# A change to a kernel

A Trainium2 kernel in Tile. Each change is traced through the code before it is run; then its result is given, and at the end why.

## The inputs

From the reference program:

~~~python
D_MODEL = 2048
BATCH = 1
SEQ = 256
DEPTH = 2
GRID_W = 64
CTX_LEN = 256
EPS = 1e-6
NA_HEADS = 16
NA_HEAD_DIM = 128
NA_WIDTH = NA_HEADS * NA_HEAD_DIM
NA_KH = 8
NA_KW = 16
SSD_HEAD_DIM = 64
SSD_WIDTH = D_MODEL
SSD_HEADS = SSD_WIDTH // SSD_HEAD_DIM
SSD_GROUPS = 8
SSD_HPG = SSD_HEADS // SSD_GROUPS
SSD_STATE = 128
SSD_CONV = 5
SSD_CHUNK = 128
SSD_XBC = SSD_WIDTH + 2 * SSD_GROUPS * SSD_STATE
SC_WIDTH = D_MODEL
SC_CONV = 3
MIX_WIDTH = NA_WIDTH + SSD_WIDTH
COL_Q = 0
COL_GATE_A = COL_Q + NA_WIDTH
COL_Z = COL_GATE_A + NA_WIDTH
COL_K = COL_Z + SSD_WIDTH
COL_V = COL_K + NA_WIDTH
COL_XBC = COL_V + NA_WIDTH
COL_DT = COL_XBC + SSD_XBC
EVEN_IN = COL_DT + 2 * SSD_HEADS
ODD_IN = 4 * SC_WIDTH
N_EVEN = (DEPTH + 1) // 2
N_ODD = DEPTH // 2
kernel_name = 'hybrid_natten_ssd_shortconv_dit'
_drawn_inputs = setup_inputs
def setup_inputs(seed: int = 0) -> dict:
    key = jax.random.key(seed)
    ks = jax.random.split(key, 21)
    nrm = jax.random.normal
    dt0 = jnp.exp(jax.random.uniform(ks[11], (N_EVEN, 2, SSD_HEADS), minval=float(np.log(1e-3)), maxval=float(np.log(1e-1))))
    return {
        'x': nrm(ks[0], (BATCH, SEQ, D_MODEL), jnp.float32),
        'c': nrm(ks[1], (BATCH, D_MODEL), jnp.float32),
        'ctx': nrm(ks[2], (BATCH, CTX_LEN, D_MODEL), jnp.float32),
        'c_ctx': nrm(ks[3], (D_MODEL,), jnp.float32),
        'ada_w': nrm(ks[4], (DEPTH, D_MODEL, 3 * D_MODEL), jnp.float32) * (0.5 * D_MODEL ** -0.5),
        'ada_b': nrm(ks[5], (DEPTH, 3 * D_MODEL), jnp.float32) * 0.02,
        'norm_g': 1.0 + 0.05 * nrm(ks[6], (DEPTH, D_MODEL), jnp.float32),
        'na_ssd_w_in': nrm(ks[7], (N_EVEN, D_MODEL, EVEN_IN), jnp.float32) * D_MODEL ** -0.5,
        'ssd_conv_w': nrm(ks[8], (N_EVEN, SSD_CONV, SSD_XBC), jnp.float32) * SSD_CONV ** -0.5,
        'ssd_conv_b': nrm(ks[9], (N_EVEN, SSD_XBC), jnp.float32) * 0.02,
        'ssd_a_log': jnp.log(jax.random.uniform(ks[10], (N_EVEN, 2, SSD_HEADS), minval=1.0, maxval=16.0)),
        'ssd_dt_bias': dt0 + jnp.log(-jnp.expm1(-dt0)),
        'ssd_d': 1.0 + 0.1 * nrm(ks[12], (N_EVEN, SSD_HEADS), jnp.float32),
        'ssd_norm_g': 1.0 + 0.05 * nrm(ks[13], (N_EVEN, SSD_WIDTH), jnp.float32),
        'q_norm_g': 1.0 + 0.05 * nrm(ks[14], (N_EVEN, NA_HEAD_DIM), jnp.float32),
        'k_norm_g': 1.0 + 0.05 * nrm(ks[15], (N_EVEN, NA_HEAD_DIM), jnp.float32),
        'na_rpb': nrm(ks[16], (N_EVEN, NA_HEADS, 2 * NA_KH - 1, 2 * NA_KW - 1), jnp.float32) * 0.1,
        'na_ssd_w_out': nrm(ks[17], (N_EVEN, MIX_WIDTH, D_MODEL), jnp.float32) * MIX_WIDTH ** -0.5,
        'sc_w_in': nrm(ks[18], (N_ODD, D_MODEL, ODD_IN), jnp.float32) * D_MODEL ** -0.5,
        'sc_conv_w': nrm(ks[19], (N_ODD, SC_CONV, SC_WIDTH), jnp.float32) * SC_CONV ** -0.5,
        'sc_w_out': nrm(ks[20], (N_ODD, SC_WIDTH, D_MODEL), jnp.float32) * SC_WIDTH ** -0.5,
    }
def setup_inputs(seed=0):
    import zlib
    import numpy as np
    out = dict(_drawn_inputs(seed))
    spreads = {}
    factors = {'ctx': 3.036,
     'ssd_conv_b': 8.0,
     'ssd_d': 7.602,
     'ssd_norm_g': 4.706,
     'q_norm_g': 8.0,
     'k_norm_g': 8.0,
     'na_rpb': 64.0}
    for name, (base, spread) in spreads.items():
        noise = np.random.default_rng([zlib.crc32(name.encode()), seed]).standard_normal(out[name].shape)
        drawn = base * np.exp(spread * noise) if base else spread * noise
        out[name] = jnp.asarray(drawn.astype(out[name].dtype))
    for name, factor in factors.items():
        out[name] = (out[name] * factor).astype(out[name].dtype)
    return out
~~~

## The kernel

This version passes the check below. Parts that the changes do not touch are left out, as marked.

~~~python
from collections import defaultdict, deque
from contextlib import ExitStack
import concourse.bass as bass
import concourse.tile as tile
from concourse import mybir
from concourse._compat import with_exitstack
F32 = mybir.dt.float32
F32R = mybir.dt.float32r
AF = mybir.ActivationFunctionType
ALU = mybir.AluOpType
AX = mybir.AxisListType
D = 2048
KB = 16
EPS = 1e-6
COL_Q, COL_G, COL_Z, COL_K, COL_V, COL_X = 0, 2048, 4096, 6144, 8192, 10240
# ... lines 16 to 29 left out
class Plan:
    NAMES = {"PE": "PE", "DVE": "DVE", "Activation": "ACT", "Pool": "POOL", "SP": "SP"}
# ... lines 32 to 34 left out
        self.w, self.r, self.last = defaultdict(float), defaultdict(float), defaultdict(float)
# ... lines 36 to 52 left out
        for _, c in a.ap[1:]:
# ... lines 54 to 79 left out
        return any(a.tensor.name.startswith("bank") for a in aps)
# ... lines 81 to 120 left out
def kernel_body(ctx: ExitStack, tc, x, cx, ada0, w0, adaT, w_in, w_out, sc_in, sc_out, rpb, small, const,
# ... lines 122 to 128 left out
    V, S, G, T, DMA = nc.vector, nc.scalar, nc.gpsimd, nc.tensor, nc.sync
    DMA2 = nc.scalar
    plan = Plan()
    E = plan.add
    def st(shape, tag, dt=F32, name=None):
        return sb.tile(list(shape), dt, tag=tag, name=name or tag, bufs=1)
# ... lines 135 to 137 left out
    NTMP, NHALF, NRAW, NW = 9, 8, 5, 3
    free_t = [st([128, 512], f"tmp{k}") for k in range(NTMP)]
    free_h = [st([128, 256], f"half{k}") for k in range(NHALF)]
    free_b = [pj.tile([128, 512], F32, tag=f"bank{k}", name=f"bank{k}", bufs=1) for k in range(8)]
    free_r = [st([128, 1024], f"raw{k}") for k in range(NRAW)]
    places = [st([128, 2112], f"w{k}", F32R) for k in range(NW)]
    WH = [t[:, :1024] for t in places]
    WL = [t[:, 1024:2048] for t in places]
    shifted = set()
    xrow = [st([128, D], "KT", name="x0")]
    more = [st([128, 1024], "QT", name="rawQ")]
# ... lines 149 to 164 left out
    tmp, half, raw_ = (lambda: take(free_t)), (lambda: take(free_h)), (lambda: take(free_r))
    two = lambda ap: ap.rearrange("p (a b) -> p a b", a=2)
    four = lambda ap: ap.rearrange("p (a b) -> p a b", a=4)
    def mm(o, l, r, start, stop):
        E(T.matmul(o, l, r, start=start, stop=stop, skip_group_check=True))
    def turn(o, i):
        k = i.shape[0]
        E(T.transpose(o, i, ident if k == 128 else ident[:k, :k]))
    urgent, side, back = [], [], []
    got = set()
# ... lines 175 to 177 left out
    def spawn(q, gen, tmps=0, halves=0, late=0):
        q.append(Task(gen, tmps, halves, late))
# ... lines 180 to 205 left out
        _, t, h = task.cond
# ... lines 207 to 210 left out
    def may(task, hor, isurg):
        eng, aps, nb = task.cond
# ... lines 213 to 228 left out
        if eng == "PE":
            if nb:
                rdy = max(rdy, sorted(plan.last[b.tensor.name] for b in free_b)[nb - 1])
            return rdy + (0 if isurg else 800 + task.late) <= now + 100
        if eng == "SP":
            return rdy <= max(t, now) + 200
        return t <= now + hor and rdy <= max(t, now) + 400
# ... lines 236 to 242 stand in the diff
        while again:
            again = False
            for q, hor in HOR[:2] if hold[0] else HOR:
                for task in list(q):
                    if not begin(task):
                        continue
                    if task.cond == "end":
                        sweep(q)
                        continue
                    if may(task, hor, q is urgent):
                        run(q, task)
                        if task.cond == "end":
                            sweep(q)
                        again = True
                        break
                if again:
                    break
    def force(ok, qs=(urgent, side)):
# ... lines 261 to 290 left out
    def banks(n):
        force(lambda: len(free_b) >= n)
        return [take(free_b) for _ in range(n)]
    def bank():
        return take(free_b)
    def give(pool, *bs):
        pool.extend(bs)
    W_ = lambda eng, *aps, nb=0: (eng, aps, nb)
    when = lambda f: ("if", f, 0)
# ... lines 300 to 303 left out
    P_ = lambda n: sm[:, _off[n][0]:_off[n][1]]
    C_ = lambda n: cs_[:, _coff[n][0]:_coff[n][1]]
    ident, strip, mask, mid, mhalf = C_("ident"), C_("strip"), C_("mask"), C_("mid"), C_("mhalf")
    U, ONES, L = strip[:, 0:128], strip[:, 128:256], strip[:, 256:384]
    loads, wq = deque(), deque()
    pos = dict(load=0, split=0, use=0)
    RAW, HL = {}, {}
# ... lines 311 to 321 stand in the diff
            if later and (not loads or (ngem[0] < loads[0][7] and len(RAW) - ngem[0] >= 5 - loads[0][7])):
                kind, key, w, r0, nb, c0, n = later.popleft()
                ngem[0] += 1
            elif loads:
                kind, key, w, r0, nb, c0, n, _ = loads.popleft()
            else:
                return
            raw = raw_()
            v = raw[:, :nb * n].rearrange("p (b c) -> p b c", b=nb)
            if w is ada0 or w is w0 or w is adaT:
                E(DMA.dma_start(raw, w[r0]))
            else:
                E(DMA.dma_start(v, w[r0:r0 + nb * 128, c0:c0 + n].rearrange("(b p) c -> p b c", p=128)))
            RAW[key] = (raw, v)
# ... lines 336 to 341 left out
    free_w, in_use = deque(range(NW)), deque()
    def place():
        in_use.append(free_w.popleft())
        return in_use[-1]
    def split():
        k = pos["split"]
        raw, v = RAW.pop(k)
        nb, n = v.shape[1], v.shape[2]
        w = place()
        if n == 64:
            while lows:
                low_part()
            W = WH[w].rearrange("p (b c) -> p b c", b=nb)
            E(S.copy(W[:, :, :64], v))
            E(V.tensor_tensor(out=W[:, :, 64:], in0=v, in1=W[:, :, :64].bitcast(F32), op=ALU.subtract))
            HL[k] = (W, None)
            pos["split"] += 1
            give_raw(raw)
            issue()
            return
        H, Lo = (places[w][:, 16:1040], places[w][:, 1040:2064]) if k in shifted else (WH[w], WL[w])
        H, Lo = (t[:, :nb * n].rearrange("p (b c) -> p b c", b=nb) for t in (H, Lo))
        E(S.copy(H, v))
        lows.append((k, H, Lo, v, raw))
        pos["split"] += 1
    def low_part():
        k, H, Lo, v, raw = lows.popleft()
        E(V.tensor_tensor(out=Lo, in0=v, in1=H.bitcast(F32), op=ALU.subtract))
        HL[k] = (H, Lo)
        give_raw(raw)
        issue()
# ... lines 373 to 392 stand in the diff
        lows_try()
        while free_w and pos["split"] in RAW:
            if plan.ready([RAW[pos["split"]][1]]) > max(plan.t["PE"], plan.t["ACT"]) + 300:
                return
            split()
            lows_try()
    def use(ahead=0):
        k = pos["use"] + ahead
        while pos["split"] <= k:
            while pos["split"] not in RAW:
                issue()
                if pos["split"] not in RAW:
                    force(lambda: pos["split"] in RAW, (urgent, side, back))
            split()
        while k not in HL:
            low_part()
        splits_try()
        return HL.pop(k)
    def used():
        pos["use"] += 1
        w = in_use.popleft()
        if w is not None:
            free_w.append(w)
        splits_try()
    def q_ada(j, *parts):
        for part in range(2):
# ... lines 419 to 427 left out
        nb = 1024 // nc_
# ... lines 429 to 432 left out
    def give_raw(raw):
        if raw.tensor.name not in once_names and not (started[0] and raw.tensor.name in spare_names):
            free_r.append(raw)
# ... lines 436 to 442 left out
    CX = lambda a: COL_X + a * 512
    CK, CV, CQ, CG = (lambda a: COL_K + a * 512), (lambda a: COL_V + a * 512), (lambda a: a * 512), (lambda a: COL_G + a * 512)
    cpad = st([128, KB, 32], "Btm", name="cpad")
# ... lines 446 to 448 left out
    E(V.scalar_tensor_tensor(out=cth, in0=cth, scalar=1.0, in1=sm[:, 0:32], op0=ALU.add, op1=ALU.mult))
    csil = st([128, 32], "csil")
    E(V.tensor_scalar(out=csil, in0=cth, scalar1=0.5, scalar2=None, op0=ALU.mult))
    E(V.tensor_copy(cpad[:, :, 0], csil[:, 0:16]))
    E(V.tensor_copy(cpad[:, :, 1], csil[:, 16:32]))
    def w_seg(j, *cs):
# ... lines 455 to 466 stand in the diff
    def q_w(j, i):
        key = NAMES[j][i]
        if key == "B":
# ... lines 470 to 511 left out
        for part in (1, 2, 3, 0):
# ... lines 513 to 516 left out
        E(V.tensor_scalar(out=o, in0=s, scalar1=1.0 / n, scalar2=eps, op0=ALU.mult, op1=ALU.add))
        E(G.tensor_tensor(out=o, in0=o, in1=mhalf[:, :w], op=ALU.pow))
    XS = {}
    ssq = st([128, 16], "ssq")
    def x_load(t):
        src = x if t < 2 else cx
        r0 = (t % 2) * 128
        xt = xrow[t] if t < 2 else st([128, D], ("KT", "KL")[t % 2], name=f"x{t}")
        for q in range(0, 4, 2):
            E(DMA.dma_start(xt[:, q * 512:(q + 2) * 512], src[r0:r0 + 128, q * 512:(q + 2) * 512]))
            XS[4 * t + q], XS[4 * t + q + 1] = (xt[:, p * 512:(p + 1) * 512] for p in (q, q + 1))
    x_load(0)
    x_load(1)
    issue()
    bs1 = st([128, 16], "bs1")
# ... lines 532 to 581 stand in the diff
            tt = slice(t * 128, (t + 1) * 128)
            o = ps[t][:, :H.shape[-1]]
            mm(o, actH[:, tt], H, first, False)
            mm(o, actH[:, tt], Lo, False, False)
            mm(o, actL[:, tt], H, False, last)
            pump()
    def mm_ws(ps, actH, actL, H, Lo, n, first, last):
        for b in range(H.shape[-1] // 128):
            bb = slice(b * 128, (b + 1) * 128)
# ... lines 591 to 599 left out
    def chunk(kb0, kind, ps, first, last, lhs=None):
        H, Lo = use()
        nb = H.shape[1]
# ... lines 603 to 612 left out
    def proj(nc_, kind, ps, nxt, leave=False):
        nb = 1024 // nc_
        for kb in range(0, KB, nb):
            if kb + 2 * nb >= KB:
                reserve[0] = nxt
            chunk(kb, kind, ps, kb == 0, kb + nb >= KB)
            if leave:
                free_rows[0] = kb + nb
        reserve[0] = 0
    A0 = st([128, KB, 2], "A0")
# ... lines 623 to 701 stand in the diff
    szf, gtf = sz.rearrange("p a b -> p (a b)"), gt.rearrange("p a b -> p (a b)")
    parK = [szf[:, 0:512], szf[:, 512:1024], gtf[:, 0:512], gtf[:, 512:1024]]
    parV = [Vt[:, t, :] for t in range(4)]
    def part_gen(j, key, t, o, p):
        yield when(lambda: j == 0 or ("part", j - 1, key, t) in got)
        yield W_("ACT" if j == 0 else "DVE", p)
        if j == 0:
            E(S.copy(o, p))
        else:
            E(V.tensor_tensor(out=o, in0=o, in1=p, op=ALU.add))
        give(free_b, p)
        got.add(("part", j, key, t))
    mrow, crow = drt([2, D], "mrow"), drt([2, D], "crow")
# ... lines 715 to 717 left out
    rowt = st([128, 128], "rowt")
    n_back = [0]
    def rows_out(col, dst, n=16):
        yield W_("PE", col, nb=1)
        ps = bank()
        turn(ps[:n, :128], col)
        yield W_("DVE", ps)
        E(V.tensor_copy(rowt[:n, :], ps[:n, :128]))
        give(free_b, ps)
        yield W_("AQ", rowt)
        E(DMA2.dma_start(dst, rowt[:n, :]))
# ... lines 729 to 731 left out
    def load_full():
        for c in range(2):
            full.append(st([128, D], ("KT", "KL")[c], name=f"full{c}"))
            E(DMA.dma_start(full[c], crow[c].partition_broadcast(128)))
    def dot(j, q, c):
        raw = RAW["dot", j, q][0]
        E(V.tensor_tensor_reduce(out=(csb, raw)[c], in0=raw, in1=full[c][:, (q % 2) * 1024:(q % 2) * 1024 + 1024], scale=1.0,
                                 scalar=0.0, op0=ALU.mult, op1=ALU.add, accum_out=part_[:, q // 2, c, q % 2:q % 2 + 1]))
# ... lines 740 to 743 left out
        if c and q == 3:
            k2 = slice(2 * j, 2 * j + 2)
            S_ = S0[:, k2, :]
            E(V.tensor_reduce(out=S_, in_=part_[:, 0:2], axis=AX.X, op=ALU.add))
# ... lines 748 to 755 stand in the diff
                yield W_("SP", crow, csb)
                E(DMA.dma_start(csb, crow[0, h * 1024:(h + 1) * 1024].partition_broadcast(128)))
                for m in blocks:
                    yield when(lambda: ("gem", m, h) in RAW and (n_dot[0] < plan.t["PE"] / 9600.0 - 22 or plan.ready([RAW["gem", m, h][0]]) + 1500 <= plan.t["DVE"]))
                    yield W_("DVE", RAW["gem", m, h][0], csb)
                    raw, _ = RAW.pop(("gem", m, h))
                    ngem[0] -= 1
                    n_dot[0] += 1
                    E(V.tensor_tensor_reduce(out=raw, in0=raw, in1=csb, scale=1.0, scalar=0.0, op0=ALU.mult, op1=ALU.add,
                                             accum_out=gp[:, h, m:m + 1]))
# ... lines 766 to 768 left out
            p2 = lambda lo, n: (gp[:, 0, lo:lo + n], gp[:, 1, lo:lo + n])
# ... lines 770 to 774 left out
            else:
                a, b = p2(0 if q == 0 else 48, 16)
                E(V.tensor_tensor(out=a, in0=a, in1=b, op=ALU.add))
                E(V.tensor_tensor(out=a, in0=a, in1=P_("ab0" if q == 0 else "ab1")[:, 32:48], op=ALU.add))
# ... lines 779 to 789 stand in the diff
            tt = slice(t * 128, (t + 1) * 128)
            mm(ps, hH[kb][:, tt], HLo[0][:, k], first and k == 0, False)
            mm(ps, hL[kb][:, tt], HLo[0][:, k], False, False)
            mm(ps, hH[kb][:, tt], HLo[1][:, k], False, last and k == 1)
            pump()
    xf_, yf_ = xtm.rearrange("p a b -> p (a b)"), yi.rearrange("p a b -> p (a b)")
    parX = [xf_[:, 0:512], xf_[:, 512:1024], yf_[:, 0:512], yf_[:, 512:1024]]
    pars = {"K": parK, "V": parV, "X": parX}
    def kv(j, key, t, HLo):
        ps, = [carry.pop(0)] if j == 7 and carry else banks(1)
        rows_(j, key, t, ps, HLo, j == 0 or key != "K" or t == 3, True)
        spawn(urgent, part_gen(j, key, t, pars[key][t], ps))
    def b_part(j):
        H, Lo = use()
        for k in range(2):
            mm_ws(psB0, hH[2 * j + k], hL[2 * j + k], H[:, k], Lo[:, k], 512, j == 0 and k == 0, j == 7 and k == 1)
        used()
    def x_part(j):
        near[0] = j + 1
        H, Lo = use()
        for b in range(4):
            ps, = banks(1)
            bb = slice(b * 128, (b + 1) * 128)
            for k in range(2):
                kb = 2 * j + k
                mm(ps, H[:, k, bb], hH[kb], k == 0, False)
                mm(ps, H[:, k, bb], hL[kb], False, False)
                mm(ps, Lo[:, k, bb], hH[kb], False, k == 1)
# ... lines 818 to 838 stand in the diff
        E(V.tensor_reduce(out=p2, in_=ps[:, 256:].rearrange("p (b g c) -> p b c g", b=2, c=32)[:, :, 0:2, :],
                          axis=AX.X, op=ALU.add))
        E(V.tensor_tensor(out=p2, in0=p2, in1=bc((P_("ab0") if part else bs1)[:, k2]), op=ALU.add))
# ... lines 842 to 847 stand in the diff
            hfs[kb] = tmp()
            hH[kb] = st([128, 512], f"hH{kb}", F32R, name=f"hH{kb}")
        c = slice(256 * k, 256 * k + 256)
        for o in (hH[kb], hfs[kb]):
            E(S.activation(o[:, c], xnT[kb][:, c], AF.Identity, scale=A0[:, kb, k:k + 1], bias=S0[:, kb, k:k + 1]))
    def h_low(kb):
        hL[kb] = st([128, 512], f"hL{kb}", F32R, name=f"hL{kb}")
        E(V.tensor_tensor(out=hL[kb], in0=hfs[kb], in1=hH[kb].bitcast(F32), op=ALU.subtract))
        give(free_t, hfs.pop(kb))
    def cast(i):
# ... lines 858 to 864 left out
    def block(j):
# ... lines 866 to 869 left out
        box = {}
# ... lines 871 to 881 left out
        if d2:
            dd.update({8: (n + 1, 0, 0), 10: (n + 1, 0, 1), 12: (n + 1, 1, 0), 15: (n + 1, 1, 1)})
        more_ = {10: lambda: h_low(2 * n), 14: lambda: h_low(2 * n + 1)}
        HLo = None
        for s_, (key, t) in enumerate(run_):
            if s_ in pre:
                pre[s_]()
            if s_ in (0, 4, 8, 10, 12):
                HLo = use()
            H, Lo = HLo
            first = not (s_ < 3 and carry)
            ps = None
            if key in "KVX":
                ps = carry.pop(0) if not first else bank()
# ... lines 896 to 919 left out
            if s_ in more_:
                more_[s_]()
            if s_ > 12:
                carry.append(ps)
            elif ps is not None:
# ... lines 925 to 939 stand in the diff
        if j == 7:
            static[0] = False
# ... lines 942 to 977 stand in the diff
                    if key == "Q":
                        rows_(j, key, t, psQ[t], HLo, False, j == 7)
                    else:
                        kv(j, key, t, HLo)
# ... lines 982 to 985 left out
    plan.RATE = Plan.RATE
    KT, KL = st([128, 4, 512], "KT", F32R), st([128, 4, 512], "KL", F32R)
    QT, QL = st([128, 4, 256], "QT", F32R), st([128, 4, 256], "QL", F32R)
    cwh = st([128, 160], "cwh")
    E(V.tensor_scalar(out=cwh, in0=P_("cw"), scalar1=0.5, scalar2=None, op0=ALU.mult))
    cbh = st([128, 32], "cbh")
    E(V.tensor_scalar(out=cbh, in0=P_("cb"), scalar1=0.5, scalar2=None, op0=ALU.mult))
    st([128, 48], "scwh")
    gqk = st([128, 1], "gqk")
    E(V.scalar_tensor_tensor(out=gqk, in0=P_("qg"), scalar=float(128 ** -0.5), in1=P_("kg"), op0=ALU.mult, op1=ALU.mult))
# ... lines 996 to 1120 left out
        E(DMA.dma_start(bass.AP(tensor=bf.tensor, offset=bf.offset, ap=[bf.ap[0], [304, 3], [1, 128]]), rpb[hd]))
# ... lines 1122 to 1211 left out
        E(V.tensor_tensor(out=VL, in0=vh, in1=VH.bitcast(F32), op=ALU.subtract))
# ... lines 1213 to 1224 left out
        E(V.tensor_tensor(out=rows4(o), in0=cols4(po[:, :256]), in1=rows4(o), op=ALU.add))
        give(free_b, po)
        E(V.tensor_tensor(out=o, in0=o, in1=gt[:, h, :], op=ALU.mult))
# ... lines 1228 to 1235 left out
        tt, rw = tmp(), half()
# ... lines 1237 to 1252 left out
        E(V.tensor_tensor(out=v4, in0=p4[:, :, :64], in1=v4, op=ALU.add))
        give(free_b, pt)
        E(V.tensor_tensor(out=v4, in0=v4, in1=per(rw[:, :64]), op=ALU.add))
# ... lines 1256 to 1258 left out
        E(S.activation(e, e, AF.Exp, scale=-1.0))
        yield W_("DVE", tt)
        E(V.tensor_scalar(out=s, in0=e, scalar1=2.0, scalar2=None, op0=ALU.add))
        E(V.reciprocal(s, s))
        yield W_("DVE", tt)
        E(V.tensor_tensor(out=s, in0=s, in1=e, op=ALU.mult))
        E(V.tensor_tensor(out=s2, in0=s, in1=s, op=ALU.mult))
        E(V.tensor_scalar(out=e, in0=s2, scalar1=1.0 / 17, scalar2=None, op0=ALU.mult))
# ... lines 1267 to 1270 left out
        E(V.scalar_tensor_tensor(out=e, in0=e, scalar=1.0, in1=s, op0=ALU.add, op1=ALU.mult))
        E(V.tensor_scalar(out=vf, in0=vf, scalar1=0.0, scalar2=None, op0=ALU.max))
        E(V.scalar_tensor_tensor(out=vf, in0=e, scalar=2.0, in1=vf, op0=ALU.mult, op1=ALU.add))
        E(V.scalar_tensor_tensor(out=four(s2m), in0=v4, scalar=-1.0, in1=per(rw[:, 64:128]), op0=ALU.mult, op1=ALU.mult))
# ... lines 1275 to 1287 left out
        t0 = plan.t["PE"]
# ... lines 1289 to 1295 left out
        E(V.tensor_scalar(out=ncs, in0=csl, scalar1=-1.0, scalar2=None, op0=ALU.mult))
# ... lines 1297 to 1300 left out
        E(V.tensor_tensor(out=wl[:, f], in0=wl[:, f], in1=dtm[:, 0, f], op=ALU.mult))
        E(V.tensor_tensor(out=wl[:, b], in0=wl[:, b], in1=dtm[:, 1, b], op=ALU.mult))
        E(V.tensor_tensor(out=wst, in0=wst, in1=dtm[:, 2:4, :], op=ALU.mult))
# ... lines 1304 to 1324 left out
        E(S.activation(acc_, p3, AF.Identity, bias=cbh[:, ch:ch + 1], scale=cwh[:, 64 + ch:64 + ch + 1]))
# ... lines 1326 to 1336 left out
        E(V.scalar_tensor_tensor(out=o, in0=th, scalar=1.0, in1=acc_, op0=ALU.add, op1=ALU.mult))
# ... lines 1338 to 1475 left out
        bc = lambda ap: ap.unsqueeze(1).to_broadcast([128, 2, 128])
# ... lines 1477 to 1521 left out
        py = bank()
# ... lines 1523 to 1543 left out
        E(V.tensor_tensor(out=sqs[0], in0=sqs[0], in1=sqs[1], op=ALU.add))
# ... lines 1545 to 1554 left out
        E(V.tensor_scalar(out=r2, in0=pst[:, 0:2], scalar1=1.0 / 256, scalar2=4 * EPS, op0=ALU.mult, op1=ALU.add))
# ... lines 1556 to 1774 left out
        def high(kb, tt):
            if kb not in hls:
                hls[kb] = st([128, 2, 256], f"hL{kb}", F32R, name=f"h1_{kb}")
                h1[kb] = (hls[kb][:, 0], hls[kb][:, 1])
            E(S.activation(hls[kb][:, 0, tt], late[kb][:, tt], AF.Identity, bias=S1[:, kb:kb + 1], scale=1.0))
# ... lines 1780 to 2110 left out
~~~

## The check

Each version is built for the chip and then run in the instruction-level simulator with its race detector on. The run must end, and the outputs must be finite and agree with the reference within bounds. A version can fail by a data race, a semaphore race, a deadlock, NaN or inf, wrong values, a read of memory that it has not written, or a refusal by the build. The simulator fills memory that was never written with NaN and refuses most reads of bytes that still belong to an earlier tile. Tile gives a tile its slot at its first write; tiles of one tag take their slots in the order in which the code first writes them, while other ready work may be reordered; a deadlock over slots is found when the kernel is built.

## Change 1, to the kernel above

~~~diff
--- before.py
+++ after.py
@@ -236,7 +236,6 @@
     def sweep(q):
         q[:] = [t for t in q if t.cond != "end"]
     hold = [False]
-    halfsplit = []
     def pump():
         splits_try()
         again = True
@@ -311,11 +310,17 @@
     onload = {}
     later = deque()
     DOTS = (3, 4, 5, 6, 7)
-    static = [False]
+    static = [True]
+    gate = [False]
     started = [False]
     ngem = [0]
     def issue():
         while (loads or later) and (free_r or (loads and callable(loads[0]))):
+            if loads and loads[0] is None:
+                if not gate[0]:
+                    return
+                loads.popleft()
+                continue
             if loads and callable(loads[0]):
                 loads.popleft()()
                 continue
@@ -373,20 +378,20 @@
     def lows_try():
         while lows and not hold[0] and plan.ready([lows[0][1]]) <= max(plan.t["PE"], plan.t["DVE"]) + 200:
             low_part()
-    def split_half(b):
+    def cast_half(b):
+        if not b:
+            place()
+            pos["split"] += 1
+        raw, v = RAW[0]
+        E(S.copy(WH[0].rearrange("p (b c) -> p b c", b=2)[:, b], v[:, b]))
+    def low_half0(b):
         raw, v = RAW[0]
         H, Lo = (w[0].rearrange("p (b c) -> p b c", b=2) for w in (WH, WL))
-        E(S.copy(H[:, b], v[:, b]))
-        def rest():
-            E(V.tensor_tensor(out=Lo[:, b], in0=v[:, b], in1=H[:, b].bitcast(F32), op=ALU.subtract))
-            if b:
-                RAW.pop(0)
-                place()
-                HL[0] = (H, Lo)
-                pos["split"] += 1
-                give_raw(raw)
-                issue()
-        halfsplit.append(rest)
+        E(V.tensor_tensor(out=Lo[:, b], in0=v[:, b], in1=H[:, b].bitcast(F32), op=ALU.subtract))
+        if b:
+            RAW.pop(0)
+            give_raw(raw)
+            issue()
     def splits_try():
         if hold[0] or static[0]:
             return
@@ -455,12 +460,14 @@
         for c in cs:
             weight(w0, 4 * j + (CK, CV, CQ, CX).index(c), 2, 0, 512)
     q_ada(0)
-    w_seg(0, CK, CV, CQ)
+    w_seg(0, CK, CV)
+    loads.append(None)
     loads.append(lambda: x_load(2))
+    w_seg(0, CQ)
     loads.append(lambda: x_load(3))
+    w_seg(0, CX)
     loads.append(lambda: E(DMA.dma_start(sm[:, NFIRST:], small[:, NFIRST:])))
     loads.append(lambda: E(DMA.dma_start(cs_[:, CFIRST:], const[:, CFIRST:])))
-    w_seg(0, CX)
     weight(w_in, 0, 2, COL_B, 256)
     q_ada(1)
     NAMES = {j: "KVQXB" if j == 7 else "XVQBK" if j % 2 == 0 else "KVQBX" for j in range(1, 8)}
@@ -532,50 +539,34 @@
     E(V.tensor_scalar(out=bs1, in0=P_("ab0")[:, 16:32], scalar1=1.0, scalar2=None, op0=ALU.add))
     xnT = [st([128, 512], ("Bl", "Cl")[kb] if kb < 2 else f"hL{kb}", name=f"xm{kb}") for kb in range(KB)]
     rx = st([128, 4], "rx")
-    def x_norm(t):
-        yield when(lambda: 4 * t + 3 in XS and (t < 2 or ("h", 0, 0) in got))
-        for q in range(4):
-            xt = XS[4 * t + q]
-            yield W_("ACT" if q % 2 == 0 else "DVE", xt)
-            jk = tmp()
-            if q % 2 == 0:
-                E(S.activation(jk, xt, AF.Square, accum_out=ssq[:, 4 * t + q:4 * t + q + 1]))
-            else:
-                E(V.tensor_tensor_reduce(out=jk, in0=xt, in1=xt, scale=1.0, scalar=0.0, op0=ALU.mult, op1=ALU.add,
-                                         accum_out=ssq[:, 4 * t + q:4 * t + q + 1]))
-            give(free_t, jk)
-        yield W_("DVE", ssq[:, 4 * t:4 * t + 4])
+    def square(t, q, act):
+        xt, jk, o = XS[4 * t + q], tmp(), ssq[:, 4 * t + q:4 * t + q + 1]
+        if act:
+            E(S.activation(jk, xt, AF.Square, accum_out=o))
+        else:
+            E(V.tensor_tensor_reduce(out=jk, in0=xt, in1=xt, scale=1.0, scalar=0.0, op0=ALU.mult, op1=ALU.add, accum_out=o))
+        give(free_t, jk)
+    def factor0(t):
         E(V.tensor_reduce(out=rx[:, t:t + 1], in_=ssq[:, 4 * t:4 * t + 4], axis=AX.X, op=ALU.add))
         rstd(rx[:, t:t + 1], rx[:, t:t + 1], D, EPS, 1)
-        for q in range(4):
-            xt = XS[4 * t + q]
-            yield W_("DVE" if q % 2 else "ACT", rx[:, t:t + 1])
-            if q % 2 == 0:
-                E(S.mul(xt, xt, rx[:, t:t + 1]))
-            else:
-                E(V.tensor_scalar(out=xt, in0=xt, scalar1=rx[:, t:t + 1], scalar2=None, op0=ALU.mult))
-    def x_pair(k2, ts):
-        yield W_("PE", *[XS[4 * t + k2 // 2] for t in ts], nb=1)
-        ps = bank()
-        n = 128 * len(ts)
+    def scale_x(t, q):
+        xt = XS[4 * t + q]
+        if q % 2 == 0:
+            E(S.mul(xt, xt, rx[:, t:t + 1]))
+        else:
+            E(V.tensor_scalar(out=xt, in0=xt, scalar1=rx[:, t:t + 1], scalar2=None, op0=ALU.mult))
+    xcol = lambda t, kb: XS[4 * t + kb // 4][:, (kb % 4) * 128:(kb % 4) * 128 + 128]
+    opened = {}
+    def pair_turn(k2, c):
+        ps = opened[k2, c] = bank()
         for k in range(2):
-            kb = 2 * k2 + k
-            for i, t in enumerate(ts):
-                turn(ps[:, k * n + i * 128:k * n + (i + 1) * 128], XS[4 * t + kb // 4][:, (kb % 4) * 128:(kb % 4) * 128 + 128])
-        yield W_("ACT", ps)
-        o = slice(ts[0] * 128, ts[0] * 128 + n)
-        E(S.copy(xnT[2 * k2][:, o], ps[:, 0:n]))
-        E(V.tensor_copy(xnT[2 * k2 + 1][:, o], ps[:, n:2 * n]))
-        give(free_b, ps)
-        got.update(("xm", t, k2) for t in ts)
-    def x_gen(c):
-        ts = (2 * c, 2 * c + 1)
-        for t in ts:
-            yield from x_norm(t)
-            if c:
-                yield from x_pair(0, (t,))
-        for k2 in range(c, KB // 2):
-            yield from x_pair(k2, ts)
+            for i in range(2):
+                turn(ps[:, k * 256 + i * 128:k * 256 + (i + 1) * 128], xcol(2 * c + i, 2 * k2 + k))
+    def pair_copy(k2, c, k):
+        ps, o = opened[k2, c], slice(256 * c, 256 * c + 256)
+        E((V.tensor_copy if k else S.copy)(xnT[2 * k2 + k][:, o], ps[:, 256 * k:256 * k + 256]))
+        if k:
+            give(free_b, opened.pop((k2, c)))
     hH, hL = [None] * KB, [None] * KB
     def mm_act(ps, actH, actL, H, Lo, first, last):
         for t in range(len(ps)):
@@ -623,79 +614,6 @@
     S0 = st([128, KB, 2], "S0")
     g0 = P_("g0")
     need, near = [0], [0]
-    def ada_gen():
-        bc = lambda ap: ap.unsqueeze(2).to_broadcast([128, 2, 2])
-        for j in range(2):
-            k2 = slice(2 * j, 2 * j + 2)
-            for part, dst in ((0, A0), (1, S0)):
-                ps = None
-                for q in range(4):
-                    key = ("ada", j, part, q)
-                    w_ = 2 if j == 0 else 4
-                    if q % w_ == 0:
-                        ks = [("ada", j, part, q + i) for i in range(w_)]
-                        yield when(lambda: all(k in RAW for k in ks))
-                        yield W_("PE", *[RAW[k][1] for k in ks], nb=0 if ps is not None else 1)
-                    if ps is None:
-                        ps = bank()
-                    raw, v = RAW.pop(key)
-                    for g in range(4):
-                        mm(ps[32 * g:32 * g + 32, :256], cpad[:, 4 * q + g, :], v[:, g, :], q == 0, q == 3)
-                    give_raw(raw)
-                    issue()
-                yield W_("ACT", ps)
-                Rt = half()
-                E(S.copy(Rt, ps[:, :256]))
-                yield W_("PE", Rt)
-                for b in range(2):
-                    turn(ps[:, 256 + b * 128:384 + b * 128], Rt[:, b * 128:(b + 1) * 128])
-                give(free_h, Rt)
-                yield W_("DVE", ps)
-                p2 = dst[:, k2, :]
-                E(V.tensor_reduce(out=p2, in_=ps[:, 256:].rearrange("p (b g c) -> p b c g", b=2, c=32)[:, :, 0:2, :],
-                                  axis=AX.X, op=ALU.add))
-                if part == 0:
-                    E(V.tensor_tensor(out=dst[:, k2, :], in0=p2, in1=bc(bs1[:, k2]), op=ALU.add))
-                    E(V.tensor_tensor(out=dst[:, k2, :], in0=dst[:, k2, :], in1=bc(g0[:, k2]), op=ALU.mult))
-                else:
-                    E(V.tensor_tensor(out=dst[:, k2, :], in0=p2, in1=bc(P_("ab0")[:, k2]), op=ALU.add))
-                give(free_b, ps)
-            for ts in ((0, 1), (2,), (3,)) if j == 0 else ((0, 1, 2, 3),):
-                yield when(lambda: all(("xm", t, j) in got for t in ts))
-                spans = [(k, slice(max(256 * k, 128 * ts[0]), min(256 * k + 256, 128 * ts[-1] + 128)))
-                         for k in range(2) if {2 * k, 2 * k + 1} & set(ts)]
-                o = slice(128 * ts[0], 128 * ts[-1] + 128)
-                for kb in (2 * j, 2 * j + 1):
-                    if j:
-                        yield when(lambda: near[0] >= j or plan.t["DVE"] <= plan.t["PE"] + 600)
-                    yield W_("ACT" if j >= 2 else "DVE", xnT[kb][:, o])
-                    hf = tmp()
-                    if hH[kb] is None:
-                        hH[kb] = st([128, 512], f"hH{kb}", F32R, name=f"hH{kb}")
-                    if ts == (0, 1):
-                        split_half(kb)
-                    for k, ok_ in spans:
-                        E(S.activation(hH[kb][:, ok_], xnT[kb][:, ok_], AF.Identity, scale=A0[:, kb, k:k + 1],
-                                       bias=S0[:, kb, k:k + 1]))
-                        if j >= 2:
-                            E(S.activation(hf[:, ok_], xnT[kb][:, ok_], AF.Identity, scale=A0[:, kb, k:k + 1],
-                                           bias=S0[:, kb, k:k + 1]))
-                            continue
-                        E(V.tensor_scalar(out=hf[:, ok_], in0=xnT[kb][:, ok_], scalar1=A0[:, kb, k:k + 1],
-                                          scalar2=S0[:, kb, k:k + 1], op0=ALU.mult, op1=ALU.add))
-                    if j >= 2:
-                        yield W_("DVE", hf)
-                    if hL[kb] is None:
-                        hL[kb] = st([128, 512], f"hL{kb}", F32R, name=f"hL{kb}")
-                    E(V.tensor_tensor(out=hL[kb][:, o], in0=hf[:, o], in1=hH[kb][:, o].bitcast(F32), op=ALU.subtract))
-                    give(free_t, hf)
-                    if ts == (0, 1):
-                        halfsplit.pop()()
-                if ts == (0, 1):
-                    hold[0] = False
-                    split()
-                    split()
-                got.update(("h", j, t) for t in ts)
     Bl, Cl = st([128, 2, 256], "Bl"), st([128, 2, 256], "Cl")
     bias = [st([128, 3, 256], f"bias{k}") for k in range(2)]
     statk, statq = st([128, 16], "statk"), st([128, 8], "statq")
@@ -748,8 +666,6 @@
             E(V.tensor_tensor(out=S_, in0=S_, in1=P_("ab0")[:, k2].unsqueeze(2).to_broadcast([128, 2, 2]), op=ALU.add))
     n_dot = [0]
     def gemv_gen():
-        yield from rows_out(csil, crow.rearrange("r (b c) -> (r b) c", c=128), 32)
-        got.add("crow")
         yield when(lambda: "dots" in got)
         for q, blocks in enumerate(GEM):
             for h in range(2):
@@ -779,11 +695,7 @@
                 yield from rows_out(a, in_rows(mrow[q // 2]))
             n_back[0] = (3, 11.5, 15)[q]
     spawn(back, gemv_gen())
-    hold[0] = True
-    spawn(urgent, x_gen(0), 1)
-    spawn(urgent, ada_gen(), 2, 1)
-    spawn(urgent, x_gen(1), 1)
-    psQ = None
+    psQ = psB0 = None
     def rows_(j, key, t, ps, HLo, first, last):
         for k in range(2):
             kb = 2 * j + k
@@ -818,21 +730,30 @@
                 pump()
             spawn(urgent, part_gen(j, "X", b, parX[b], ps))
         used()
-    def ada_sum(j, part):
-        ps = bank()
-        for q in range(4):
-            raw, v = RAW.pop(("ada", j, part, q))
-            for g in range(4):
-                mm(ps[32 * g:32 * g + 32, :256], cpad[:, 4 * q + g, :], v[:, g, :], q == 0, q == 3)
-            give_raw(raw)
-            issue()
+    adab = {}
+    def ada_q(j, part, q):
+        if q == 0:
+            adab[j, part] = bank()
+        ps = adab[j, part]
+        raw, v = RAW.pop(("ada", j, part, q))
+        for g in range(4):
+            mm(ps[32 * g:32 * g + 32, :256], cpad[:, 4 * q + g, :], v[:, g, :], q == 0, q == 3)
+        give_raw(raw)
+        issue()
+    def ada_copy(j, part):
+        ps = adab.pop((j, part))
         Rt = half()
         E(S.copy(Rt, ps[:, :256]))
         return j, part, ps, Rt
-    def ada_turn(j, part, ps, Rt):
+    def ada_sum(j, part):
+        for q in range(4):
+            ada_q(j, part, q)
+        return ada_copy(j, part)
+    def ada_turns(j, part, ps, Rt):
         for b in range(2):
             turn(ps[:, 256 + b * 128:384 + b * 128], Rt[:, b * 128:(b + 1) * 128])
         give(free_h, Rt)
+    def ada_out(j, part, ps, Rt):
         k2 = slice(2 * j, 2 * j + 2)
         bc = lambda ap: ap.unsqueeze(2).to_broadcast([128, 2, 2])
         p2 = (A0, S0)[part][:, k2, :]
@@ -842,6 +763,9 @@
         if not part:
             E(V.tensor_tensor(out=p2, in0=p2, in1=bc(g0[:, k2]), op=ALU.mult))
         give(free_b, ps)
+    def ada_turn(*a):
+        ada_turns(*a)
+        ada_out(*a)
     hfs = {}
     def h_act(kb, k):
         if not k:
@@ -925,15 +849,270 @@
                 o = pars[key][t]
                 E(V.tensor_tensor(out=o, in0=o, in1=ps, op=ALU.add))
                 give(free_b, ps)
+    def first():
+        nonlocal psQ, psB0
+        ev, box = [], {}
+        def at_(t, f, *a):
+            ev.append((t, len(ev), f, a))
+        def warm(n):
+            ps = bank()
+            for _ in range(n):
+                turn(ps[:, :128], ident)
+            give(free_b, ps)
+        def opened_gate():
+            gate[0] = True
+            issue()
+        def high(kb, c):
+            if hH[kb] is None:
+                hH[kb] = st([128, 512], f"hH{kb}", F32R, name=f"hH{kb}")
+            k = c.start // 256
+            E(S.activation(hH[kb][:, c], xnT[kb][:, c], AF.Identity, scale=A0[:, kb, k:k + 1], bias=S0[:, kb, k:k + 1]))
+        def rest(kb, c):
+            hf = box["hf", kb, c.start] = tmp()
+            k = c.start // 256
+            E(V.tensor_scalar(out=hf[:, c], in0=xnT[kb][:, c], scalar1=A0[:, kb, k:k + 1], scalar2=S0[:, kb, k:k + 1],
+                              op0=ALU.mult, op1=ALU.add))
+        def lows_(kb, c):
+            if hL[kb] is None:
+                hL[kb] = st([128, 512], f"hL{kb}", F32R, name=f"hL{kb}")
+            hf = box.pop(("hf", kb, c.start))
+            E(V.tensor_tensor(out=hL[kb][:, c], in0=hf[:, c], in1=hH[kb][:, c].bitcast(F32), op=ALU.subtract))
+            give(free_t, hf)
+        def weights(k):
+            HLo = use()
+            box["w", k] = HLo
+        def prod(key, t, k, term, ps, first_, last):
+            H, Lo = box["w", key]
+            tt = slice(t * 128, (t + 1) * 128)
+            mm(ps, (hH, hL, hH)[term][k][:, tt], (H, H, Lo)[term][:, k], first_, last)
+        def out_(key, t):
+            ps = box.pop((key, t))
+            E(S.copy(pars[key][t], ps))
+            give(free_b, ps)
+        def raw_turn(t):
+            ps = box["x", t] = bank()
+            for k in range(2):
+                turn(ps[:, k * 128:k * 128 + 128], xcol(t, k))
+        def r_turn(t):
+            turn(box["x", t][:, 256:384], rx[:, t:t + 1].to_broadcast([128, 128]))
+        def r_scale(t, k):
+            ps = box["x", t]
+            E(V.tensor_copy(rrow[:, t * 128 - 256:t * 128 - 128], ps[:, 256:384])) if not k else None
+            E(V.tensor_tensor(out=xnT[k][:, t * 128:t * 128 + 128], in0=ps[:, k * 128:k * 128 + 128],
+                              in1=rrow[:, t * 128 - 256:t * 128 - 128], op=ALU.mult))
+            if k:
+                give(free_b, box.pop(("x", t)))
+        rrow = half()
+        lat = slice(0, 256)
+        psQ = [bank(), bank()]
+        w3 = "KVQ"
+        for t, a, b in ((0, 5.2, 6.0), (0, 6.4, 6.65), (1, 8.0, 8.0), (1, 9.3, 9.6)):
+            q = 0 if (t, a) in ((0, 5.2), (1, 8.0)) else 2
+            at_(a, square, t, q, True)
+            at_(b, square, t, q + 1, False)
+        at_(6.5, warm, 22)
+        at_(7.4, factor0, 0)
+        at_(10.4, factor0, 1)
+        for q, t in ((1, 8.81), (0, 8.85), (3, 9.2), (2, 10.1)):
+            at_(t, scale_x, 0, q)
+        for q, t in ((0, 11.3), (1, 11.3), (3, 11.8), (2, 12.0)):
+            at_(t, scale_x, 1, q)
+        for k2, t in enumerate((12.2, 12.65, 13.7, 14.15, 15.1, 15.55, 16.75, 17.2)):
+            at_(t, pair_turn, k2, 0)
+            at_(t + 0.5, pair_copy, k2, 0, 0)
+            at_(t + 0.55, pair_copy, k2, 0, 1)
+        for q, t in enumerate((10.5, 11.8, 13.15, 14.6)):
+            at_(t, ada_q, 0, 0, q)
+        for q, t in enumerate((16.2, 17.65, 18.25, 19.5)):
+            at_(t, ada_q, 0, 1, q)
+        at_(15.15, lambda: box.update(A=ada_copy(0, 0)))
+        at_(16.0, lambda: ada_turns(*box["A"]))
+        at_(16.4, lambda: ada_out(*box["A"]))
+        at_(17.7, opened_gate)
+        at_(18.8, warm, 5)
+        at_(20.05, lambda: box.update(S=ada_copy(0, 1)))
+        at_(20.5, lambda: ada_turns(*box["S"]))
+        at_(20.75, lambda: ada_out(*box["S"]))
+        at_(20.85, cast_half, 0)
+        for kb, a, d, l in ((0, 21.4, 21.35, 22.05), (1, 22.6, 23.1, 23.5)):
+            at_(a, high, kb, lat)
+            at_(d, rest, kb, lat)
+            at_(l, lows_, kb, lat)
+        at_(22.0, cast_half, 1)
+        at_(22.45, low_half0, 0)
+        at_(23.95, low_half0, 1)
+        def k_lat(k, term):
+            for t in range(2):
+                if k == 0 and term == 0:
+                    box["K", t] = bank()
+                H, Lo = (w[0].rearrange("p (b c) -> p b c", b=2) for w in (WH, WL))
+                tt = slice(t * 128, (t + 1) * 128)
+                mm(box["K", t], (hH, hL, hH)[term][k][:, tt], (H, H, Lo)[term][:, k], k == 0 and term == 0, k == 1 and term == 2)
+        for k in range(2):
+            for term in range(3):
+                at_(22.1 + 1.5 * k + 0.5 * term, k_lat, k, term)
+        def high_terms(key, t):
+            ps = psQ[t] if key == "Q" else bank()
+            box[key, t] = ps
+            k_ = "KVQ".index(key)
+            H = WH[k_].rearrange("p (b c) -> p b c", b=2)
+            tt = slice(t * 128, (t + 1) * 128)
+            for k in range(2):
+                mm(ps, hH[k][:, tt], H[:, k], k == 0, False)
+                mm(ps, hL[k][:, tt], H[:, k], False, False)
+        def low_terms(key, t):
+            k_ = "KVQ".index(key)
+            Lo = WL[k_].rearrange("p (b c) -> p b c", b=2)
+            tt = slice(t * 128, (t + 1) * 128)
+            for k in range(2):
+                mm(box[key, t], hH[k][:, tt], Lo[:, k], False, key != "Q" and k == 1)
+            if key == "Q":
+                box.pop((key, t))
+        at_(23.2, cast, 1)
+        at_(25.4, low, 1)
+        for t in range(2):
+            at_(25.1 + 0.9 * t, high_terms, "V", t)
+            at_(26.9 + 0.45 * t, low_terms, "V", t)
+        at_(24.25, square, 2, 0, True)
+        at_(25.05, square, 2, 2, True)
+        at_(24.65, square, 2, 1, False)
+        at_(26.65, square, 2, 3, False)
+        at_(27.4, factor0, 2)
+        at_(26.0, cast, 2)
+        at_(28.5, low, 2)
+        for t in range(2):
+            at_(27.8 + 0.9 * t, high_terms, "Q", t)
+            at_(29.6 + 0.45 * t, low_terms, "Q", t)
+        at_(27.05, out_, "K", 0)
+        at_(27.6, square, 3, 0, True)
+        at_(27.75, square, 3, 1, False)
+        at_(28.5, square, 3, 2, True)
+        at_(29.3, square, 3, 3, True)
+        at_(28.05, raw_turn, 2)
+        at_(29.05, r_turn, 2)
+        at_(29.75, r_scale, 2, 0)
+        at_(30.05, r_scale, 2, 1)
+        at_(30.35, factor0, 3)
+        at_(31.0, out_, "K", 1)
+        at_(31.5, out_, "V", 0)
+        at_(31.3, raw_turn, 3)
+        at_(31.9, r_turn, 3)
+        at_(32.0, r_scale, 3, 0)
+        at_(32.3, r_scale, 3, 1)
+        for t, t0 in ((2, 30.1), (3, 32.2)):
+            c = slice(t * 128, t * 128 + 128)
+            for k in range(2):
+                at_(t0 + 0.45 * k, high, k, c)
+                at_(t0 + 0.3 + 0.65 * k, rest, k, c)
+                at_(t0 + 0.65 + 0.65 * k, lows_, k, c)
+        def all_terms(key, t):
+            high_terms(key, t)
+            low_terms(key, t)
+        def free_q():
+            free_w.append(in_use[2])
+            in_use[2] = None
+        def free_kv():
+            for k in range(3):
+                HL.pop(k, None)
+                pos["use"] += 1
+                w = in_use.popleft()
+                if w is not None:
+                    free_w.append(w)
+        at_(30.5, free_q)
+        for i, (key, t) in enumerate((("K", 2), ("V", 2), ("K", 3), ("V", 3))):
+            at_(30.6 + 1.363 * i, all_terms, key, t)
+        at_(36.0, free_kv)
+        at_(33.1, cast, 3)
+        at_(34.2, low, 3)
+        at_(34.15, out_, "V", 1)
+        at_(34.7, out_, "K", 2)
+        at_(35.25, out_, "V", 2)
+        at_(35.8, out_, "K", 3)
+        at_(36.4, out_, "V", 3)
+        at_(37.0, cast, 4)
+        at_(38.0, low, 4)
+        def x_tile(b):
+            if b == 0:
+                weights("X")
+            H, Lo = box["w", "X"]
+            ps = box["X", b] = bank()
+            bb = slice(b * 128, (b + 1) * 128)
+            for k in range(2):
+                mm(ps, H[:, k, bb], hH[k], k == 0, False)
+                mm(ps, H[:, k, bb], hL[k], False, False)
+                mm(ps, Lo[:, k, bb], hH[k], False, k == 1)
+            if b == 3:
+                used()
+        def b_tile(k):
+            nonlocal psB0
+            if k == 0:
+                weights("B")
+                psB0 = [bank(), bank()]
+            H, Lo = box["w", "B"]
+            for t in range(2):
+                tt = slice(t * 128, (t + 1) * 128)
+                mm(psB0[t], H[:, k, tt], hH[k], k == 0, False)
+                mm(psB0[t], H[:, k, tt], hL[k], False, False)
+                mm(psB0[t], Lo[:, k, tt], hH[k], False, False)
+            if k == 1:
+                used()
+        for b, t in enumerate((36.05, 37.4, 41.2, 42.6)):
+            at_(t, x_tile, b)
+            at_(t + 1.45, out_, "X", b)
+        for q, t in enumerate((35.2, 34.8, 35.7, 35.9)):
+            at_(t if q % 2 else t, scale_x, 2, q)
+        for q, t in enumerate((37.7, 36.4, 37.0, 39.3)):
+            at_(t, scale_x, 3, q)
+        for k2, t in ((1, 38.7), (2, 46.9), (3, 47.4), (4, 49.1), (5, 49.6), (6, 50.1), (7, 50.6)):
+            at_(t, pair_turn, k2, 1)
+            at_(t + 0.5, pair_copy, k2, 1, 0)
+            at_(t + 0.55, pair_copy, k2, 1, 1)
+        for q in range(4):
+            at_(39.2 + 0.5 * q, ada_q, 1, 0, q)
+            at_(44.0 + 0.5 * q, ada_q, 1, 1, q)
+        at_(41.3, lambda: box.update(A=ada_copy(1, 0)))
+        at_(42.55, lambda: ada_turns(*box["A"]))
+        at_(42.8, lambda: ada_out(*box["A"]))
+        at_(46.1, lambda: box.update(S=ada_copy(1, 1)))
+        at_(46.6, lambda: ada_turns(*box["S"]))
+        at_(46.9, lambda: ada_out(*box["S"]))
+        at_(46.05, b_tile, 0)
+        at_(47.8, b_tile, 1)
+        for i, kb in enumerate((2, 3)):
+            for k in range(2):
+                c = slice(256 * k, 256 * k + 256)
+                at_(47.6 + 1.2 * i + 0.6 * k, high, kb, c)
+                at_(47.55 + 1.7 * i + 0.45 * k, rest, kb, c)
+            for k in range(2):
+                c = slice(256 * k, 256 * k + 256)
+                at_(48.8 + 1.7 * i + 0.45 * k, lows_, kb, c)
+        at_(43.0, cast, 5)
+        at_(44.1, low, 5)
+        at_(45.0, cast, 6)
+        at_(45.4, low, 6)
+        def crow_turn():
+            ps = box["crow"] = bank()
+            turn(ps[:32, :128], csil)
+        def crow_copy():
+            ps = box.pop("crow")
+            E(V.tensor_copy(rowt[:32, :], ps[:32, :128]))
+            give(free_b, ps)
+        at_(43.95, crow_turn)
+        at_(44.5, crow_copy)
+        at_(45.9, lambda: E(DMA2.dma_start(crow.rearrange("r (b c) -> (r b) c", c=128), rowt[:32, :])))
+        for _, _, f, a in sorted(ev, key=lambda e: e[:2]):
+            f(*a)
+        give(free_h, rrow)
     for j in range(8):
         need[0] = j
+        if j == 0:
+            first()
+            continue
         if j == 1:
             plan.RATE = 360.0
             give(free_r, *more)
+            load_full()
             issue()
-            force(lambda: ("h", 1, 3) in got and all(("xm", t, 7) in got for t in (2, 3)) and not urgent, (urgent, side, back))
-            load_full()
-            static[0] = True
         if 0 < j < 7:
             block(j)
             continue
@@ -942,36 +1121,7 @@
             got.add("dots")
             got.update(("part", 6, key, t) for key in "KVX" for t in range(4))
             got.update(("h", 7, t) for t in range(4))
-        force(lambda: ("h", j, 0 if j == 0 else 3) in got, (urgent,) if j == 0 else (urgent, side))
-        if j == 0:
-            w3 = [use(k) for k in range(3)]
-            psQ = banks(2)
-            psk = banks(2)
-            for k in range(2):
-                for i, (a_, w_) in enumerate(((hH, 0), (hL, 0), (hH, 1))):
-                    for t in range(2):
-                        mm(psk[t], a_[k][:, t * 128:(t + 1) * 128], w3[0][w_][:, k], k == 0 and i == 0, k == 1 and i == 2)
-            for t in range(2):
-                spawn(urgent, part_gen(j, "K", t, parK[t], psk[t]))
-            pump()
-            for t in range(2):
-                kv(j, "V", t, w3[1])
-            for t in range(2):
-                rows_(j, "Q", t, psQ[t], w3[2], True, False)
-            for t in range(2, 4):
-                force(lambda: ("h", j, t) in got, (urgent,))
-                if t == 3:
-                    free_w.append(in_use[2])
-                    in_use[2] = None
-                    splits_try()
-                for key, k in (("K", 0), ("V", 1)):
-                    kv(j, key, t, w3[k])
-            for k in range(3):
-                used()
-            x_part(j)
-            psB0 = banks(2)
-            b_part(j)
-        else:
+        if j == 7:
             for key in "KVQ":
                 HLo = use()
                 for t in range(2 if key == "Q" else 4):
~~~

### Trace

1. The hunks, in order.
   - `halfsplit` is removed.
   - `issue()`: `static` starts True, and a `None` entry in `loads` stops `issue()` until `gate[0]`.
   - `split_half` becomes `cast_half` and `low_half0`, on `WH[0]`, `WL[0]` and `RAW[0]`.
   - Load order becomes K, V, None, x2, Q, x3, X, two constant DMAs, B, ada 1.
   - `x_norm`, `x_pair` and `x_gen` become `square`, `factor0`, `scale_x`, `pair_turn` and `pair_copy` (`ssq`, `rx`, `xnT`, banks).
   - `ada_gen` is removed; `ada_sum` and `ada_turn` are divided into parts.
   - `gemv_gen` no longer writes `crow`.
   - A new `first()` holds events `at_(time, f, ...)` for the whole of j = 0.
   - The j = 0 branch and the `force` at j = 1 go; `load_full` moves.

2. Does the gate close a loop? With the nine `free_r` tiles, the first loads are ada part 0 q0 to q3, part 1 q0 to q3 and K. Of the five `ada_q` calls at 10.5 to 16.2 the first gives a raw for V; at the other four `issue()` meets `None` and the raws stay free. `ada_q(0,1,1)` at 17.65 frees one raw; `issue()` meets `None` and returns. At 17.7 `opened_gate` runs with that raw free, pops `None`, runs `x_load(2)`, loads Q, then runs the callable `x_load(3)`. Every `pair_turn(k2, 0)` ends by 17.2, so the KT and KL slots of x0 and x1 have their last reads earlier in the code. This closes.

3. Are later raws present when cast? X and B come at 17.7. `opened_gate` at 17.7 and the frees at 23.95 and 25.4 bring ada 1 part 0; 28.5, 34.2, 38.0 and 39.2 bring part 1; 39.7 brings chunk 5 for `cast(5)` at 43.0; 40.2 brings chunk 6 for 45.0. The body of `cast` is left out, so only presence is settled.

4. Places. `cast_half(0)` takes place 0, and casts 1 and 2 would take 1 and 2. `free_q` at 30.5 frees place 2, after the Q low terms at 29.6 and 30.05. Cast 3 takes place 2. `free_kv` at 36.0 frees 0 and 1, after V for t = 3 at 34.689. `use()` for X then sees `pos["use"]` = 3. K never enters `HL`, but `HL.pop(k, None)` tolerates that. Consistent.

5. PSUM banks. `psQ` holds two throughout. One ada bank and two overlapping pair banks make five near 12.7. K t0, t1 and V t0, t1 make six at 26.0; `out_("K",0)` at 27.05 drops one before `raw_turn(2)` at 28.05. K2 at 30.6 makes six, and the count stays at six or less up to 34.7. B at 46.05 adds two after X is drained. Eight suffice. Transposes and accumulations that overlap use separate banks, and within an ada bank the copy at 15.15 precedes the turns at 16.0.

6. Slot sharing of `xm2` with `hL[2]`: reads of `xnT[2]` are at 47.55, 47.6, 48.0 and 48.2; the first `lows_(2, ...)` is at 48.8. For kb = 3 the reads end at 49.7 and the write starts at 50.5. The old tile's readers come first. `hL[0]` and `hL[1]` have tags of their own, since `xm0` and `xm1` use Bl and Cl.

7. `crow`: `turn` at 43.95, copy at 44.5, DMA at 45.9, and `load_full` only at j = 1. The write is traced before the read. `r_turn` feeds a broadcast of `rx` to PE from SBUF and writes PSUM; `r_scale` first copies it to SBUF `rrow`, so its multiply has only one PSUM input, as the Trainium skill's PSUM page requires on VectorE.

8. Latent columns of K, first trips. `k_lat(0,0)` at 22.1 reads `hH[0]` from 21.4; `k_lat(0,1)` at 22.6 reads `hL[0]` from 22.05; `k_lat(0,2)` at 23.1 reads `WL[0]` from 22.45. For k = 1 the reads are at 23.6, 24.1 and 24.6, and the writes at 22.6, 23.5 and 23.95. All six have an earlier writer for columns 0 to 255.

9. The same question for t = 2. The events are `at_(t0 + 0.45 * k, high, k, c)` and `at_(t0 + 0.65 + 0.65 * k, lows_, k, c)` with t0 = 30.1. So `high` runs at 30.1 and 30.55, `lows_` at 30.75 and 31.4. K for t = 2 is `at_(30.6 + 1.363 * i, all_terms, key, t)` with i = 0, thus 30.6. Does it read what is not yet there? `all_terms` calls `high_terms`, which emits `mm(ps, hL[k][:, tt], H[:, k], False, False)` for k = 0 and 1 with `tt` = 256 to 383.

10. Is there another writer of `hL[0][:, 256:384]`? Calls of `lows_` on kb 0 before 30.6 have `lat`, slice(0, 256), alone. `hL[kb]` comes from `st(...)` once, and the old `ada_gen` that filled the columns is removed. `h_low` allocates tiles of its own for later blocks. No printed line writes those columns earlier.

11. Could the scheduler put the write first? `for _, _, f, a in sorted(ev, ...)` calls the functions in time order, and Tile derives dependencies from that order: the matmul at 30.6 is a read, the subtract at 30.75 a later write, so the write is made to wait for the read. The times do not act as waits. The tile has its slot from the write at 22.05, so the allocator has no reason to stop it; the bytes at columns 256 to 383 are simply unwritten.

12. t = 3 repeats it in part: t0 = 32.2 gives `lows_` at 32.85 and 33.5, and K for t = 3 is at 33.326, so `hL[1][:, 384:512]` is read before 33.5. V for t = 2 at 31.963 and V for t = 3 at 34.689 come after their lows.

13. Weighing: gate, raws, places and banks hold on the counts made. The read of `hL[0]` and `hL[1]` at columns 256 to 383 by K's third tile is fixed by emission order, hence certain on every schedule. The simulator has NaN in those bytes. The origin is a read of memory never written, and that is the expected first failure.

Verdict before the run: it reads memory that it has not written, or goes out of bounds (chance of passing: 4 in 100).

### Result

The version read memory that it had not written, or went out of bounds.

~~~text
RuntimeError: Attempt to read data for sbuf tensor hL0_327 (id: 80) accessed memory that's uninitialized
~~~

## Trying a fix

Steps 9 to 12 found it: `hL0_327` is `hL[0]`, read at columns 256 to 383 by K for t = 2 at 30.6, before `lows_` at 30.75 and 31.4. Step 12's t = 3 slip, 33.326 before 33.5, is mended by the same later start.

~~~diff
--- before.py
+++ after.py
@@ -1021,5 +1021,5 @@
         at_(30.5, free_q)
         for i, (key, t) in enumerate((("K", 2), ("V", 2), ("K", 3), ("V", 3))):
-            at_(30.6 + 1.363 * i, all_terms, key, t)
+            at_(31.45 + 1.363 * i, all_terms, key, t)
         at_(36.0, free_kv)
         at_(33.1, cast, 3)
~~~

The products now come at 31.45, 32.813, 34.176 and 35.539, after the `lows_` calls ending at 31.4 and 33.5. Each still precedes its `out_`, and V for t = 3 precedes `free_kv` at 36.0. Six banks are the most held from 31.45 on, so eight suffice. The simulator stopped early in the run, so a fault in later, partly left-out blocks remains the main risk. Chance of passing: 83 in 100.

The patched version passed the check.

The pass confirms that the later start removes the failing read. It does not show that the second slip, at t = 3, would have failed alone, since one number mends both, and the patched version was not run on a chip. The patch cures the fault: all four products follow the writes they read. It gives up K's place for t = 2 ahead of `raw_turn(3)` at 31.3. No printed line shows another place to mend.

## Why change 1 failed

The rule is the checker's, stated in the section on the check and by the message: no read of unwritten bytes by a matmul such as this one. Which access comes first is set by the code's own sort of the events.

The before version was guarded by `force(lambda: ("h", j, t) in got, (urgent,))` ahead of those matmuls.

On a chip (not run) the fault would be real: the matmul would multiply whatever those bytes held and add the products into K for t = 2.

The trace in hindsight. The trace's forecast was right. Steps 9 to 11 decided it and hold. Step 3 rests partly on `cast` and `low`, whose bodies are left out; the pass of the patched version bears out that the raws were present there, but not which free brought each one. Step 12's second fault, the early read of `hL[1]`, was not reached by the failing run; in the patched version K for t = 3 is at 34.176, after the write at 33.5.

To carry over. When waits on completion markers are replaced by a hand-timed event list sorted by time, compare, for each read of a slice of columns, its time with the time of the write that must give it those bytes, since sorting enforces only the numbers given.
